# A change to a kernel

A Trainium2 kernel in Tile. Each change is traced through the code before it is run; then its result is given, and at the end why.

## The inputs

From the reference program:

~~~python
D_MODEL = 2048
BATCH = 1
SEQ = 256
DEPTH = 4
N_MIXERS = 3
EPS = 1e-6
BLOCK = 128
NEG_INF = -1e30
N_BUCKETS = 32
MAX_DISTANCE = 128
N_BIAS_HEADS = 32
MEM_LEN = 256
MEM_HEADS = 4
MEM_HEAD_DIM = 256
MEM_WIDTH = MEM_HEADS * MEM_HEAD_DIM
SELF_WIDTH = D_MODEL
BRANCH_WIDTH = SELF_WIDTH + MEM_WIDTH
A_HEADS = 16
A_Q_LORA = 1536
A_KV_LORA = 512
A_NOPE = 128
A_ROPE = 64
A_V = 128
ROPE_THETA = 10000.0
A_IN = A_Q_LORA + A_KV_LORA + A_ROPE + MEM_WIDTH + BRANCH_WIDTH
B_HEADS = N_BIAS_HEADS
B_KV_HEADS = 4
B_HEAD_DIM = 64
IDX_HEADS = 16
IDX_DIM = 64
IDX_TOPK_MAX = 256
B_IN = (B_HEADS * B_HEAD_DIM + 2 * B_KV_HEADS * B_HEAD_DIM + IDX_HEADS * IDX_DIM
        + IDX_DIM + IDX_HEADS + MEM_WIDTH + BRANCH_WIDTH)
C_HEADS = N_BIAS_HEADS
C_KV_HEADS = 4
C_HEAD_DIM = 64
WINDOW = 128
C_IN = C_HEADS * C_HEAD_DIM + 2 * C_KV_HEADS * C_HEAD_DIM + MEM_WIDTH + BRANCH_WIDTH
N_A = (DEPTH + 2) // 3
N_B = (DEPTH + 1) // 3
N_C = DEPTH // 3
_drawn_inputs = setup_inputs
def setup_inputs(seed: int = 0) -> dict:
    key = jax.random.key(seed)
    ks = jax.random.split(key, 16)
    nrm = jax.random.normal
    f32 = jnp.float32
    return {
        "x": nrm(ks[0], (BATCH, SEQ, D_MODEL), f32),
        "mem": nrm(ks[1], (BATCH, MEM_LEN, D_MODEL), f32),
        "norm_in": 1.0 + 0.02 * nrm(ks[2], (DEPTH, D_MODEL), f32),
        "final_norm": 1.0 + 0.02 * nrm(ks[3], (D_MODEL,), f32),
        "mem_norm": 1.0 + 0.02 * nrm(ks[4], (D_MODEL,), f32),
        "rel_bias": 0.2 * nrm(ks[5], (N_BUCKETS, N_BIAS_HEADS), f32),
        "w_in_a": nrm(ks[6], (N_A, D_MODEL, A_IN), f32) * D_MODEL ** -0.5,
        "a_q_norm": 1.0 + 0.02 * nrm(ks[7], (N_A, A_Q_LORA), f32),
        "w_uq": nrm(ks[8], (N_A, A_Q_LORA, A_HEADS * (A_NOPE + A_ROPE)), f32) * A_Q_LORA ** -0.5,
        "a_kv_norm": 1.0 + 0.02 * nrm(ks[9], (N_A, A_KV_LORA), f32),
        "w_ukv": nrm(ks[10], (N_A, A_KV_LORA, A_HEADS * (A_NOPE + A_V)), f32) * A_KV_LORA ** -0.5,
        "w_in_b": nrm(ks[11], (N_B, D_MODEL, B_IN), f32) * D_MODEL ** -0.5,
        "w_in_c": nrm(ks[12], (N_C, D_MODEL, C_IN), f32) * D_MODEL ** -0.5,
        "c_sinks": nrm(ks[13], (N_C, C_HEADS), f32),
        "w_mem_kv": nrm(ks[14], (DEPTH, D_MODEL, 2 * MEM_WIDTH), f32) * D_MODEL ** -0.5,
        "w_out": nrm(ks[15], (DEPTH, BRANCH_WIDTH, D_MODEL), f32) * BRANCH_WIDTH ** -0.5,
    }
def setup_inputs(seed=0):
    import zlib
    import numpy as np
    out = dict(_drawn_inputs(seed))
    spreads = {}
    factors = {'norm_in': 3.601,
     'final_norm': 2.943,
     'mem_norm': 8.0,
     'a_q_norm': 8.0,
     'a_kv_norm': 8.0,
     'c_sinks': 5.247}
    for name, (base, spread) in spreads.items():
        noise = np.random.default_rng([zlib.crc32(name.encode()), seed]).standard_normal(out[name].shape)
        drawn = base * np.exp(spread * noise) if base else spread * noise
        out[name] = __import__('jax').numpy.asarray(drawn.astype(out[name].dtype))
    for name, factor in factors.items():
        out[name] = (out[name] * factor).astype(out[name].dtype)
    return out
~~~

## The kernel

This version passes the check below.

~~~python
import math
from contextlib import ExitStack
import concourse.bass as bass
import concourse.tile as tile
from concourse import mybir
from concourse._compat import with_exitstack
F32 = mybir.dt.float32
F32R = mybir.dt.float32r
I32 = mybir.dt.int32
AF = mybir.ActivationFunctionType
OP = mybir.AluOpType
AX = mybir.AxisListType
P = 128
S = 256
D = 2048
EPS = 1e-6
NEG = -1e30
TAKEN = -3e38
BIG = 3e38
A_QL, A_KVL, A_ROPE, A_NOPE = 1536, 512, 64, 128
MEMW = 1024
ST = 2
N_TAB = 384
PQ, AUX, WR = 5, 3, 5
@with_exitstack
def kernel_body(ctx: ExitStack, tc: tile.TileContext, a: dict, out: bass.AP,
                             kinds=(0, 1, 2, 0)):
    nc = tc.nc
    depth = len(kinds)
    cst = ctx.enter_context(tc.tile_pool(name="cst", bufs=1))
    wp = ctx.enter_context(tc.tile_pool(name="wp", bufs=1))
    act = ctx.enter_context(tc.tile_pool(name="act", bufs=1))
    wk = ctx.enter_context(tc.tile_pool(name="wk", bufs=1))
    ps = ctx.enter_context(tc.tile_pool(name="ps", bufs=1, space=bass.MemoryType.PSUM))
    dr = ctx.enter_context(tc.tile_pool(name="dr", bufs=1, space=bass.MemoryType.DRAM))
    def misc(name, dt=F32):
        return ps.tile([P, 512], dt, name=name, tag="mp", bufs=4)
    def tmp(name, n=512, dt=F32):
        return wk.tile([P, n], dt, name=name, tag=f"t{n}", bufs=3)
    def small(name, n, dt=F32, bufs=None):
        return wk.tile([P, n], dt, name=name, tag=f"s{n}" if bufs is None else name,
                       bufs=bufs or 6)
    def f32(ap):
        return ap.bitcast(F32)
    def part_tile(dt=F32R):
        return wk.tile([P, 512], dt, name="hl", tag="hl", bufs=3)
    def copy_act(o, i, scale=1.0):
        nc.scalar.activation(o, i, AF.Copy, scale=scale)
    def split(hi, lo, src):
        copy_act(hi, src)
        nc.vector.tensor_sub(lo, src, f32(hi))
    x = [cst.tile([P, D], F32, name=f"x{t}") for t in range(2)]
    xin = a["x"].rearrange("b (t p) d -> t p (b d)", p=P)
    min_ = a["mem"].rearrange("b (t p) d -> t p (b d)", p=P)
    ident = cst.tile([P, P], F32, name="ident")
    nc.scalar.dma_start(ident, a["c_ident"])
    rows = cst.tile([P, P], F32, name="rows")
    mrow = []
    def vectors(src, o, n, eng):
        if len(src.shape) == 2:
            src = src.rearrange("l d -> (l d)")
        eng.dma_start(rows[o:o + n, :], src.rearrange("(r c) -> r c", c=P))
    def memory_rows(c):
        q = act.tile([P, 2, 512], F32, name="mrow", tag="pq", bufs=PQ)
        mrow.append(q)
        for t in range(2):
            eng = nc.scalar if t else nc.sync
            eng.dma_start(q[:, t, :], min_[t][:, c * 512:(c + 1) * 512])
    gvec = cst.tile([P, P], F32, name="gvec")
    def vectors_T(o, n):
        gp = misc("gp")
        nc.tensor.transpose(gp[:, :n], rows[o:o + n, :], ident[o:o + n, o:o + n])
        nc.vector.tensor_copy(gvec[:, o:o + n], gp[:, :n])
    memory_rows(0)
    vectors(a["mem_norm"], 0, 16, nc.gpsimd)
    memory_rows(1)
    vectors_T(0, 16)
    warm = small("warm", 2)
    nc.vector.memset(warm, 0.0)
    nc.scalar.activation(warm, warm, AF.Exp)
    identr = cst.tile([P, P], F32R, name="identr")
    nc.vector.tensor_copy(identr, ident)
    ones = cst.tile([P, P], F32, name="ones")
    nc.vector.memset(ones, 1.0)
    caus = cst.tile([P, S], F32, name="caus")
    cos = cst.tile([P, 2, A_ROPE], F32, name="cos")
    sin = cst.tile([P, 2, A_ROPE], F32, name="sin")
    nsink = cst.tile([P, 32], F32, name="nsink")
    def late_constants():
        for c in range(2):
            for t in range(2):
                cs = slice(c * 1024, (c + 1) * 1024)
                nc.sync.dma_start(x[t][:, cs], xin[t][:, cs])
        vectors(a["norm_in"], 64, 64, nc.sync)
        vectors(a["a_q_norm"], 32, 24, nc.sync)
        vectors(a["a_kv_norm"], 56, 8, nc.sync)
        vectors_T(64, 64)
        vectors_T(32, 32)
        tc.keep_in_program_order(nc.gpsimd.dma_start(caus, a["c_caus"]))
        tc.keep_in_program_order(nc.gpsimd.dma_start(cos, a["c_cos"].rearrange("(t p) d -> p t d", p=P)))
        tc.keep_in_program_order(nc.gpsimd.dma_start(sin, a["c_sin"].rearrange("(t p) d -> p t d", p=P)))
        sk = a["c_sinks"]
        tc.keep_in_program_order(nc.gpsimd.dma_start(
            nsink, bass.AP(tensor=sk.tensor, offset=sk.offset, ap=[[0, P], [1, 32]])))
        nc.vector.tensor_scalar(nsink, nsink, -1.0, None, op0=OP.mult)
    flat = [dr.tile([32, N_TAB], F32, name=f"flat{v}") for v in range(2)]
    tabs = [[dr.tile([P, 8, N_TAB], F32, name=f"tab{v}{g}") for g in range(4)] for v in range(2)]
    def bias_table(v):
        oh = wk.tile([32, N_TAB], F32, name="oh", tag="t512", bufs=3)
        nc.gpsimd.dma_start(oh, a["c_onehot"])
        rb = wk.tile([32, 32], F32, name="rb", tag="rb", bufs=1)
        nc.gpsimd.dma_start(rb, a["rel_bias"])
        mk = wk.tile([32, N_TAB], F32, name=f"mk{v}", tag="t512", bufs=3)
        nc.gpsimd.dma_start(mk, a["c_tabmask"][v])
        pt = misc("pt")
        nc.tensor.matmul(pt[:32, :N_TAB], rb, oh, start=True, stop=True)
        tb = act.tile([P, 2, 4, S], F32, name=f"tb{v}", tag="y", bufs=2)[:32, 0, :2, :].rearrange(
            "p a b -> p (a b)")[:, :N_TAB]
        nc.vector.tensor_add(tb, pt[:32, :N_TAB], mk)
        nc.gpsimd.dma_start(flat[v], tb)
    def table_copies(v, g):
        src = bass.AP(tensor=flat[v].tensor, offset=flat[v].offset + g * 8 * N_TAB,
                      ap=[[0, P], [1, 8 * N_TAB]])
        tc.keep_in_program_order(nc.gpsimd.dma_start(tabs[v][g].rearrange("p h n -> p (h n)"), src))
    def rsqrt_mean(dst, ssq, n):
        m = ssq.shape[-1]
        v = small("rv", m)
        nc.vector.tensor_scalar(v, ssq, 1.0 / n, EPS, op0=OP.mult, op1=OP.add)
        i0 = small("ri", m, I32)
        nc.vector.tensor_scalar(i0, v.bitcast(I32), 1, None, op0=OP.arith_shift_right)
        i1 = small("rj", m, I32)
        nc.vector.tensor_scalar(i1, i0, -1.0, float(0x5F3759DF), op0=OP.mult, op1=OP.add)
        y = i1.bitcast(F32)
        for it in range(3):
            u = small("ru", m)
            nc.vector.scalar_tensor_tensor(u, y, -0.5, y, op0=OP.mult, op1=OP.mult)
            w = small("rw", m)
            nc.vector.tensor_mul(w, u, v)
            y2 = dst if it == 2 else small("ry", m)
            nc.vector.scalar_tensor_tensor(y2, w, 1.5, y, op0=OP.add, op1=OP.mult)
            y = y2
    def spread(dst, cols):
        pr = misc("spr")
        for t in range(2):
            dg = wk.tile([P, S], F32, name="dg", tag="z", bufs=3)[:, :P]
            nc.vector.tensor_scalar(dg, ident, cols[:, t:t + 1], None, op0=OP.mult)
            nc.tensor.matmul(pr[:, t * P:(t + 1) * P], ones, dg, start=True, stop=True)
        nc.vector.tensor_copy(dst, pr[:, :S])
    def to_features(dst, t, src, gcol, n=4):
        tp = misc("tp")
        for j in range(n):
            nc.tensor.transpose(tp[:, j * P:(j + 1) * P], src[:, j * P:(j + 1) * P], ident)
        xg = tmp("xg")
        nc.vector.tensor_mul(xg[:, :n * P].rearrange("p (j c) -> p j c", j=n),
                             tp[:, :n * P].rearrange("p (j c) -> p j c", j=n),
                             gvec[:, gcol:gcol + n][:, :, None].to_broadcast([P, n, P]))
        sl = slice(t * P, (t + 1) * P)
        g3 = xg[:, :n * P].rearrange("p (j c) -> p j c", j=n)
        split(dst[:, 0, :n, sl], dst[:, 1, :n, sl], g3)
    def square_sum(col, src):
        junk = tmp("junk")
        nc.scalar.activation(junk[:, :src.shape[-1]], src, AF.Square, accum_out=col)
    def stage(w, k0, m, cols):
        n = cols[1] if len(cols) == 2 else cols[1] * cols[4]
        wr = wp.tile([P, ST * 512], F32, name="wr", tag="wr", bufs=WR)
        src = w[k0 * P:(k0 + m) * P, :].rearrange("(k p) n -> p k n", p=P)
        dst = wr[:, :m * n].rearrange("p (k n) -> p k n", k=m)
        if len(cols) == 2:
            nc.sync.dma_start(dst, src[:, :, cols[0]:cols[0] + n])
        else:
            c0, r, step, off, width = cols
            for k in range(m):
                nc.sync.dma_start(dst[:, k, :].rearrange("p (r c) -> p r c", r=r),
                                  src[:, k, c0:c0 + r * step].rearrange("p (r c) -> p r c", r=r)
                                  [:, :, off:off + width])
        return wr, n
    def parts_of(wr, c0, n):
        wh = wp.tile([P, 512], F32R, name="wh", tag="wh", bufs=3)
        wl = wp.tile([P, 512], F32R, name="wl", tag="wl", bufs=3)
        split(wh[:, :n], wl[:, :n], wr[:, c0:c0 + n])
        return wh, wl
    def rows_by(xt, kts, w, k0, cols, name):
        acc = [ps.tile([P, 512], F32, name=f"acc_{name}{t}", tag="acc", bufs=4) for t in range(2)]
        for s in range(0, kts, ST):
            m = min(ST, kts - s)
            wr, n = stage(w, k0 + s, m, cols)
            for k in range(m):
                wh, wl = parts_of(wr, k * n, n)
                q = xt[(s + k) // 4]
                for t in range(2):
                    xh, xl = (q[:, v, (s + k) % 4, t * P:(t + 1) * P] for v in range(2))
                    first, last = s + k == 0, s + k == kts - 1
                    nc.tensor.matmul(acc[t][:, :n], xh, wh[:, :n], start=first, stop=False)
                    nc.tensor.matmul(acc[t][:, :n], xh, wl[:, :n], start=False, stop=False)
                    nc.tensor.matmul(acc[t][:, :n], xl, wh[:, :n], start=False, stop=last)
        return acc
    def columns_by(xt, kts, w, k0, cols, name):
        acc = [ps.tile([P, 2, S], F32, name=f"acc_{name}{j}", tag="acc", bufs=4) for j in range(2)]
        for s in range(0, kts, 2 * ST):
            m = min(2 * ST, kts - s)
            wr, n = stage(w, k0 + s, m, cols)
            for k2 in range(0, m, 2):
                wh, wl = parts_of(wr, k2 * S, 2 * S)
                for k in range(2):
                    kt = s + k2 + k
                    q = xt[kt // 4]
                    for j in range(2):
                        o = k * S + j * P
                        nc.tensor.matmul(acc[j], wh[:, o:o + P], q[:, :, kt % 4, :],
                                         start=kt == 0, stop=False)
                    for j in range(2):
                        o = k * S + j * P
                        nc.tensor.matmul(acc[j][:, 0, :], wl[:, o:o + P], q[:, 0, kt % 4, :],
                                         start=False, stop=kt == kts - 1)
        return acc
    def total(acc, name="z"):
        z = wk.tile([P, S], F32, name=name, tag="z", bufs=3)
        copy_act(z, acc[:, 1, :])
        nc.vector.tensor_add(z, z, acc[:, 0, :])
        return z
    def head_parts(dst, acc):
        for j in range(2):
            copy_act(dst[:, 0, j, :], acc[j][:, 0, :])
            z = wk.tile([P, S], F32, name="zl", tag="z", bufs=3)
            nc.vector.tensor_sub(z, acc[j][:, 0, :], f32(dst)[:, 0, j, :])
            nc.vector.tensor_add(dst[:, 1, j, :], z, acc[j][:, 1, :])
    class Norm:
        def __init__(self, layer):
            self.layer = layer
            self.ss = small("xss", 8, bufs=2)
            self.at = []
        def chunk(self, c):
            q = act.tile([P, 2, 4, S], F32R, name="xT", tag="xT", bufs=4)
            self.at.append(q)
            for t in range(2):
                src = x[t][:, c * 512:(c + 1) * 512]
                to_features(q, t, src, 64 + self.layer * 16 + c * 4)
                square_sum(self.ss[:, t * 4 + c:t * 4 + c + 1], src)
        def finish(self):
            s2 = small("xs2", 2)
            nc.vector.tensor_reduce(s2, self.ss.rearrange("p (t c) -> p t c", t=2), AX.X, OP.add)
            self.rstd = small("xr", 2, bufs=3)
            rsqrt_mean(self.rstd, s2, D)
            self.eighth = small("x8", 2, bufs=3)
            nc.vector.tensor_scalar(self.eighth, self.rstd, 0.125, None, op0=OP.mult)
            half = small("xh", 2)
            nc.vector.tensor_scalar(half, self.rstd, 0.5, None, op0=OP.mult)
            self.half = wk.tile([P, S], F32, name="half", tag="half", bufs=1)
            spread(self.half, half)
        def col(self, which, t):
            return getattr(self, which)[:, t:t + 1]
    mkT = [[dr.tile([P, 2, 2, S], F32R, name=f"mkT{i}{h}") for h in range(4)] for i in range(depth)]
    mv = [[dr.tile([P, 2, 2, 512], F32R, name=f"mv{i}{p}") for p in range(2)] for i in range(depth)]
    def memory():
        mrstd = cst.tile([P, 2], F32, name="mrstd")
        m16 = cst.tile([P, 2], F32, name="m16")
        mbc = act.tile([P, S], F32, name="mbc", tag="kr", bufs=1)
        mss = small("mss", 8, bufs=2)
        mT = []
        for c in range(4):
            if c < 2:
                memory_rows(c + 2)
            q = act.tile([P, 2, 4, S], F32R, name="mT", tag=f"big{c}")
            mT.append(q)
            for t in range(2):
                to_features(q, t, mrow[c][:, t, :], c * 4)
                square_sum(mss[:, t * 4 + c:t * 4 + c + 1], mrow[c][:, t, :])
        s2 = small("ms2", 2)
        nc.vector.tensor_reduce(s2, mss.rearrange("p (t c) -> p t c", t=2), AX.X, OP.add)
        rsqrt_mean(mrstd, s2, D)
        nc.vector.tensor_scalar(m16, mrstd, 0.0625, None, op0=OP.mult)
        spread(mbc, m16)
        copies = [(v, g) for v in range(2) for g in range(4)]
        for i in range(depth):
            w = a["w_mem_kv"][i]
            for p_ in range(2):
                acc = rows_by(mT, 16, w, 0, (MEMW + p_ * 512, 512), "mv")
                v = [act.tile([P, 2, 512], F32R, name="mv", tag="aux", bufs=AUX) for z in range(2)]
                for t in range(2):
                    sc = mrstd[:, t:t + 1]
                    copy_act(v[0][:, t, :], acc[t], scale=sc)
                    nc.vector.scalar_tensor_tensor(v[1][:, t, :], acc[t], sc, f32(v[0])[:, t, :],
                                                   op0=OP.mult, op1=OP.subtract)
                for z in range(2):
                    nc.gpsimd.dma_start(mv[i][p_][:, z], v[z])
                if i == p_ == 0:
                    late_constants()
                for h in (2 * p_, 2 * p_ + 1):
                    acc = columns_by(mT, 16, w, 0, (h * 256, 256), "mk")
                    kT = act.tile([P, 2, 2, S], F32R, name="mkT", tag="pq", bufs=PQ)
                    for j in range(2):
                        z = total(acc[j])
                        zs = wk.tile([P, S], F32, name="zs", tag="z", bufs=3)
                        nc.vector.tensor_mul(zs, z, mbc)
                        split(kT[:, 0, j, :], kT[:, 1, j, :], zs)
                    nc.gpsimd.dma_start(mkT[i][h], kT)
                step = 2 * i + p_
                if step == 0:
                    for c in range(4):
                        nm.chunk(c)
                    nm.finish()
                    bias_table(0)
                    bias_table(1)
                for c in copies[:2 if step == 1 else 1]:
                    table_copies(*c)
                copies = copies[2 if step == 1 else 1:]
    def transposed(dst, srcs):
        for i0 in range(0, len(srcs), 4):
            i1 = min(len(srcs), i0 + 4)
            tp = misc("tr", F32R)
            for i in range(i0, i1):
                nc.tensor.transpose(tp[:, (i - i0) * P:(i - i0 + 1) * P], srcs[i], identr)
            copy_act(dst(i0, i1), f32(tp)[:, :(i1 - i0) * P].rearrange("p (j c) -> p j c", c=P))
    def gate(nm, w, c0):
        gT = act.tile([P, 4, S], F32, name="gT", tag="gT", bufs=2)
        for h in range(2):
            acc = columns_by(nm.at, 16, w, 0, (c0 + h * S, S), "g")
            for j in range(2):
                z = total(acc[j])
                hz = wk.tile([P, S], F32, name="hz", tag="z", bufs=3)
                nc.vector.tensor_mul(hz, z, nm.half)
                th = wk.tile([P, S], F32, name="th", tag="e", bufs=4)
                nc.scalar.activation(th, hz, AF.Tanh)
                nc.vector.scalar_tensor_tensor(gT[:, 2 * h + j, :], th, 1.0, hz, op0=OP.add, op1=OP.mult)
        return gT
    def gated(y, o, gT, j):
        yt = tmp("yt")
        nc.vector.tensor_mul(yt, o, gT[:, j:j + 2, :].rearrange("p a b -> p (a b)"))
        y3 = yt.rearrange("p (a b) -> p a b", a=2)
        split(y[:, 0, j:j + 2, :], y[:, 1, j:j + 2, :], y3)
    def normalized(e, r, n):
        copy_act(e[:, :n], e[:, :n], scale=r)
    def weights_T(es, blocks):
        tp = misc("ptp")
        for i, (b, k) in enumerate(blocks):
            nc.tensor.transpose(tp[:, i * P:(i + 1) * P], es[b][:, k * P:(k + 1) * P], ident)
        return tp
    def attend(o, v, pT):
        nc.tensor.matmul(o, v[0], pT[:, :S], start=True, stop=False)
        nc.tensor.matmul(o[:, P:], v[1], pT[:, S:S + P], start=False, stop=True)
    def masked_softmax(score, bias, scale=None, nsk=None):
        es = []
        mn, sm = small("mn", 2), small("sm", 2)
        for b in range(2):
            n = (b + 1) * P
            sp = score(b)
            u = wk.tile([P, S], F32, name="u", tag="e", bufs=4)
            bi = bias(b, n)
            if b == 0:
                nc.vector.tensor_add(u[:, :n], sp[:, n:2 * n], bi)
                bi = u[:, :n]
            nc.vector.tensor_tensor_reduce(u[:, :n], sp[:, :n], bi, -1.0,
                                           nsk if nsk is not None else BIG,
                                           op0=OP.add, op1=OP.min, accum_out=mn[:, b:b + 1])
            e = wk.tile([P, S], F32, name="e", tag="e", bufs=4)
            if scale is None:
                nc.scalar.activation(e[:, :n], u[:, :n], AF.Exp, bias=mn[:, b:b + 1], scale=-1.0,
                                     accum_out=sm[:, b:b + 1])
            else:
                ms = small("ms", 2)
                nc.vector.tensor_mul(ms[:, :1], mn[:, b:b + 1], scale[0][:, b:b + 1])
                nc.scalar.activation(e[:, :n], u[:, :n], AF.Exp, bias=ms[:, :1],
                                     scale=scale[1][:, b:b + 1], accum_out=sm[:, b:b + 1])
            es.append(e)
        r = small("rc", 2)
        if nsk is not None:
            d = small("sd", 2)
            nc.vector.tensor_scalar(d, mn, nsk, None, op0=OP.subtract)
            e2 = small("se", 2)
            nc.scalar.activation(e2, d, AF.Exp)
            s3 = small("sa", 2)
            nc.vector.tensor_add(s3, sm, e2)
            nc.vector.reciprocal(r, s3)
        else:
            nc.vector.reciprocal(r, sm)
        for b in range(2):
            normalized(es[b], r[:, b:b + 1], (b + 1) * P)
        return weights_T(es, [(0, 0), (1, 0), (1, 1)])
    def memory_project(nm, i, w, mq0, g0, part):
        kT, qT = [], []
        v = [act.tile([P, 2, 512], F32R, name="mvr", tag="aux", bufs=AUX) for z in range(2)]
        for z in range(2):
            nc.gpsimd.dma_start(v[z], mv[i][part][:, z])
        for h in range(2):
            k = act.tile([P, 2, 2, S], F32R, name="mkr", tag="pq", bufs=PQ)
            nc.gpsimd.dma_start(k, mkT[i][2 * part + h])
            kT.append(k)
            acc = columns_by(nm.at, 16, w, 0, (mq0 + part * 512 + h * 256, 256), "mq")
            q = act.tile([P, 2, 2, S], F32R, name="mqT", tag="pq", bufs=PQ)
            head_parts(q, acc)
            qT.append(q)
        return nm, kT, v, qT, gate(nm, w, g0 + 2048 + part * 512)
    def memory_attend(nm, kT, v, qT, gT):
        y = act.tile([P, 2, 4, S], F32R, name="y", tag="y", bufs=2)
        for h in range(2):
            es = []
            mn, sm = small("mn", 2), small("sm", 2)
            for b in range(2):
                sp = misc("msp")
                qs = slice(b * P, (b + 1) * P)
                seq = [(qT[h][:, u, k, qs], kT[h][:, v_, k, :])
                       for k in range(2) for u, v_ in ((0, 0), (0, 1), (1, 0))]
                for n_, (l, r_) in enumerate(seq):
                    nc.tensor.matmul(sp[:, :S], l, r_, start=n_ == 0, stop=n_ == len(seq) - 1)
                nc.vector.tensor_reduce(mn[:, b:b + 1], sp[:, :S], AX.X, OP.max, negate=True)
                ms = small("ms", 2)
                nc.vector.tensor_mul(ms[:, :1], mn[:, b:b + 1], nm.col("rstd", b))
                e = wk.tile([P, S], F32, name="e", tag="e", bufs=4)
                nc.scalar.activation(e, sp[:, :S], AF.Exp, bias=ms[:, :1], scale=nm.col("rstd", b),
                                     accum_out=sm[:, b:b + 1])
                es.append(e)
            r = small("rc", 2)
            nc.vector.reciprocal(r, sm)
            for b in range(2):
                normalized(es[b], r[:, b:b + 1], S)
            tp = weights_T(es, [(0, 0), (1, 0), (0, 1), (1, 1)])
            pH, pL = (wk.tile([P, 512], F32R, name="pT", tag="pT", bufs=2) for z in range(2))
            split(pH, pL, tp)
            o = misc("mo")
            for j in range(2):
                c = (2 * h + j) * P
                seq = [(v[z][:, t, c:c + P], p_[:, t * S:(t + 1) * S])
                       for t in range(2) for z, p_ in ((0, pH), (0, pL), (1, pH))]
                for n_, (l, r_) in enumerate(seq):
                    nc.tensor.matmul(o[:, j * S:(j + 1) * S], l, r_, start=n_ == 0, stop=n_ == 5)
            gated(y, o, gT, 2 * h)
        return y
    def rope(dst, src, t, n):
        cb = cos[:, t, None, :].to_broadcast([P, n, A_ROPE])
        q = A_ROPE // 2
        rot = wk.tile([P, 4, A_ROPE], F32, name="rot", tag="rot", bufs=1)[:, :n]
        nc.vector.tensor_mul(rot[:, :, :q], src[:, :, q:], sin[:, t, None, :q].to_broadcast([P, n, q]))
        nc.vector.tensor_mul(rot[:, :, q:], src[:, :, :q], sin[:, t, None, q:].to_broadcast([P, n, q]))
        nc.vector.tensor_mul(dst, src, cb)
        nc.vector.tensor_add(dst, dst, rot)
    class Latent:
        def __init__(self, nm, i, j):
            self.nm, self.i, self.j = nm, i, j
            self.w = a["w_in_a"][j]
            self.mq0 = A_QL + A_KVL + A_ROPE
            self.g0 = self.mq0 + MEMW
        def first(self):
            nm, w, j = self.nm, self.w, self.j
            self.cT = [act.tile([P, 2, 4, S], F32R, name=f"cT{c}", tag=f"big{c}")
                       for c in range(4)]
            acc1 = rows_by(nm.at, 16, w, 0, (A_QL, 288), "kva")
            rows_ = act.tile([P, 2, 512], F32, name="ckv", tag="aux", bufs=AUX)
            for t in range(2):
                copy_act(rows_[:, t, :288], acc1[t][:, :288], scale=nm.col("rstd", t))
            acc2 = rows_by(nm.at, 16, w, 0, (A_QL + 288, 288), "kvb")
            ks = small("kss", 2, bufs=2)
            self.kr = act.tile([P, 2, S], F32R, name="kr", tag="kr", bufs=1)
            for t in range(2):
                copy_act(rows_[:, t, 288:], acc2[t][:, :224], scale=nm.col("rstd", t))
                square_sum(ks[:, t:t + 1], rows_[:, t, :])
                raw = wk.tile([P, S], F32, name="krw", tag="z", bufs=3)
                copy_act(raw[:, :A_ROPE], acc2[t][:, 224:288], scale=nm.col("rstd", t))
                kr = wk.tile([P, 1, A_ROPE], F32, name="krr", tag="krr", bufs=1)
                rope(kr, raw[:, None, :A_ROPE], t, 1)
                hl = wk.tile([P, 2, 2, A_ROPE], F32R, name="krh", tag="krh", bufs=1)
                for d in range(2):
                    split(hl[:, 0, d, :], hl[:, 1, d, :], kr[:, 0, :])
                transposed(lambda i0, i1: self.kr[:, i0:i1, t * P:(t + 1) * P],
                           [hl[:, v_].rearrange("p a b -> p (a b)") for v_ in range(2)])
            kvr = small("kvr", 2, bufs=3)
            rsqrt_mean(kvr, ks, A_KVL)
            for t in range(2):
                copy_act(rows_[:, t, :], rows_[:, t, :], scale=kvr[:, t:t + 1])
                to_features(self.cT[3], t, rows_[:, t, :], 56 + j * 4)
            sq = wk.tile([P, S], F32, name="cqs", tag="sco0", bufs=1)
            for c in range(6):
                acc = columns_by(nm.at, 16, w, 0, (c * 256, 256), "cq")
                for m in range(2):
                    n = 2 * c + m
                    z = total(acc[m])
                    s1 = sq if n == 0 else wk.tile([P, S], F32, name="cq1", tag="e", bufs=4)
                    nc.scalar.activation(s1, z, AF.Square)
                    if n:
                        nc.vector.tensor_add(sq, sq, s1)
                    gc = gvec[:, 32 + j * 12 + n:33 + j * 12 + n]
                    hi, lo = (self.cT[n // 4][:, v, n % 4, :] for v in range(2))
                    copy_act(hi, z, scale=gc)
                    nc.vector.scalar_tensor_tensor(lo, z, gc, f32(hi), op0=OP.mult, op1=OP.subtract)
            pr = misc("cqp")
            for t in range(2):
                nc.tensor.matmul(pr[:, t:t + 1], sq[:, t * P:(t + 1) * P], ones[:, :1], start=True, stop=True)
            s1 = small("cs1", 2)
            nc.vector.tensor_mul(s1, pr[:, :2], nm.rstd)
            s2 = small("cs2", 2)
            nc.vector.tensor_mul(s2, s1, nm.rstd)
            qn = small("qr", 2)
            rsqrt_mean(qn, s2, A_QL)
            qr = small("qx", 2)
            nc.vector.tensor_mul(qr, qn, nm.rstd)
            self.scale = small("qs", 2, bufs=2), small("qsn", 2, bufs=2)
            for z, sg in zip(self.scale, (1.0, -1.0)):
                nc.vector.tensor_scalar(z, qr, sg * (A_NOPE + A_ROPE) ** -0.5, None, op0=OP.mult)
        def project(self, g):
            j = self.j
            wq, wkv = a["w_uq"][j], a["w_ukv"][j]
            qn, kn = [], []
            qr = act.tile([P, 4, S], F32R, name="qrT", tag="aux", bufs=AUX)
            v = act.tile([P, 2, 512], F32, name="va", tag="aux", bufs=AUX)
            acc = rows_by(self.cT[:3], 12, wq, 0, (g * 768, 4, 192, A_NOPE, A_ROPE), "qr")
            for t in range(2):
                rr = wk.tile([P, 4, A_ROPE], F32, name="qrr", tag="z", bufs=3)
                rope(rr, acc[t][:, :S].rearrange("p (h d) -> p h d", h=4), t, 4)
                rs = wk.tile([P, 4, 2, A_ROPE], F32R, name="qrs", tag="qrs", bufs=1)
                split(rs[:, :, 0, :], rs[:, :, 1, :], rr)
                transposed(lambda i0, i1: qr[:, i0:i1, t * P:(t + 1) * P],
                           [rs[:, h].rearrange("p a b -> p (a b)") for h in range(4)])
            for half in range(2):
                acc = columns_by(self.cT[:3], 12, wq, 0, (g * 768 + half * 384, 2, 192, 0, A_NOPE), "qn")
                q = act.tile([P, 2, 2, S], F32R, name="qn", tag="pq", bufs=PQ)
                head_parts(q, acc)
                qn.append(q)
            for half in range(2):
                acc = columns_by(self.cT[3:], 4, wkv, 0, (g * 1024 + half * 512, 2, 256, 0, A_NOPE), "kn")
                k = act.tile([P, 2, 2, S], F32R, name="kn", tag="pq", bufs=PQ)
                head_parts(k, acc)
                kn.append(k)
            acc = rows_by(self.cT[3:], 4, wkv, 0, (g * 1024, 4, 256, A_NOPE, A_NOPE), "va")
            for t in range(2):
                copy_act(v[:, t, :], acc[t])
            return qn, qr, kn, v, gate(self.nm, self.w, self.g0 + g * 512)
        def attend(self, qn, qr, kn, v, gT):
            y = act.tile([P, 2, 4, S], F32R, name="y", tag="y", bufs=2)
            for h in range(4):
                def score(b):
                    sp = misc("sp")
                    qs = slice(b * P, (b + 1) * P)
                    q, k, z = qn[h // 2], kn[h // 2], h % 2
                    if b == 0:
                        seq = [(q[:, 0, z, qs], k[:, :, z, :P]), (q[:, 1, z, qs], k[:, :, z, :P]),
                               (qr[:, h, qs], self.kr[:, :, :P])]
                    else:
                        seq = [(q[:, 0, z, qs], k[:, 0, z, :]), (q[:, 0, z, qs], k[:, 1, z, :]),
                               (q[:, 1, z, qs], k[:, 0, z, :]),
                               (qr[:, h, qs], self.kr[:, 0, :]), (qr[:, h, qs], self.kr[:, 1, :])]
                    for n_, (l, r_) in enumerate(seq):
                        nc.tensor.matmul(sp[:, :S], l, r_, start=n_ == 0, stop=n_ == len(seq) - 1)
                    return sp
                tp = masked_softmax(score, lambda b, n: caus[:, S - n:], self.scale)
                pT = wk.tile([P, 512], F32, name="pT", tag="pT", bufs=2)
                copy_act(pT[:, :3 * P], tp[:, :3 * P])
                if h % 2 == 0:
                    o = misc("o")
                attend(o[:, (h % 2) * S:(h % 2 + 1) * S],
                       [v[:, t, h * P:(h + 1) * P] for t in range(2)], pT)
                if h % 2 == 1:
                    gated(y, o, gT, h - 1)
            return y
    class Grouped:
        def __init__(self, nm, i, sparse):
            self.nm, self.i, self.sparse = nm, i, sparse
            self.w = a["w_in_b"][0] if sparse else a["w_in_c"][0]
            self.kv0 = 2048
            self.mq0 = 2560 + (1104 if sparse else 0)
            self.g0 = self.mq0 + MEMW
        def first(self):
            nm, w = self.nm, self.w
            acc = rows_by(nm.at, 16, w, 0, (self.kv0, 512), "kv")
            self.k = act.tile([P, 4, 2, S], F32R, name="kd", tag="big0")
            vs = act.tile([P, 4, S], F32, name="vs", tag="aux", bufs=AUX)
            self.v, self.sel = vs[:, :2, :], vs[:, 2:, :]
            for t in range(2):
                sc = nm.col("rstd", t)
                self.dup(lambda i0, i1: self.k.rearrange("p g v s -> p (g v) s")
                         [:, i0:i1, t * P:(t + 1) * P], acc[t][:, :S], sc, 4)
                copy_act(self.v[:, t, :], acc[t][:, S:], scale=sc)
            if self.sparse:
                self.select()
            self.vz = [act.tile([P, 2, 9 * 64], F32R, name="vz", tag=f"big{1 + z}") for z in range(2)]
            for z in range(2):
                nc.gpsimd.memset(f32(self.vz[z]), 0.0)
            for t in range(2):
                hi, lo = (self.vz[z][:, t, 64:].rearrange("p (g c) -> p g c", c=P)[:, :, :64] for z in range(2))
                split(hi, lo, self.v[:, t, :].rearrange("p (g c) -> p g c", c=64))
        def dup(self, dst, src, sc, n):
            s3 = src.rearrange("p (g d) -> p g d", g=n)
            for g0 in range(0, n, 2):
                m = min(2, n - g0)
                hl = part_tile()[:].rearrange("p (g v e d) -> p g v e d", g=2, v=2, e=2)
                for d in range(2):
                    copy_act(hl[:, :m, 0, d, :], s3[:, g0:g0 + m], scale=sc)
                    nc.vector.scalar_tensor_tensor(hl[:, :m, 1, d, :], s3[:, g0:g0 + m], sc,
                                                   f32(hl)[:, :m, 0, d, :], op0=OP.mult, op1=OP.subtract)
                transposed(lambda i0, i1: dst(2 * g0 + i0, 2 * g0 + i1),
                           [hl[:, g, v].rearrange("p a b -> p (a b)")
                            for g in range(m) for v in range(2)])
        def stacked(self, dst, src, sc, n):
            s3 = src.rearrange("p (g d) -> p g d", g=n)
            for g0 in range(0, n, 4):
                hl = part_tile()[:].rearrange("p (g v d) -> p g v d", g=4, v=2)
                copy_act(hl[:, :, 0, :], s3[:, g0:g0 + 4], scale=sc)
                nc.vector.scalar_tensor_tensor(hl[:, :, 1, :], s3[:, g0:g0 + 4], sc, f32(hl)[:, :, 0, :],
                                               op0=OP.mult, op1=OP.subtract)
                transposed(lambda i0, i1: dst(g0 + i0, g0 + i1),
                           [hl[:, g].rearrange("p a b -> p (a b)") for g in range(4)])
        def select(self):
            nm, w = self.nm, self.w
            iqT = [act.tile([P, 8, S], F32R, name="iqT", tag=f"big{1 + z}") for z in range(2)]
            ikd = act.tile([P, 2, S], F32R, name="ikd", tag="kr", bufs=1)
            iw = small("iw", 32, bufs=2)
            h0 = 0
            for n in (8, 4, 4):
                cols = n * 64 + (80 if h0 == 12 else 0)
                acc = rows_by(nm.at, 16, w, 0, (2560 + h0 * 64, cols), "iq")
                for t in range(2):
                    sc = nm.col("rstd", t)
                    sl = slice(t * P, (t + 1) * P)
                    self.stacked(lambda i0, i1: iqT[h0 // 8][:, h0 % 8 + i0:h0 % 8 + i1, sl],
                                 acc[t][:, :n * 64], sc, n)
                    if h0 == 12:
                        self.dup(lambda i0, i1: ikd[:, i0:i1, sl], acc[t][:, 256:320], sc, 1)
                        copy_act(iw[:, t * 16:(t + 1) * 16], acc[t][:, 320:336], scale=sc)
                h0 += n
            nc.vector.tensor_scalar(iw, iw, 0.25, None, op0=OP.mult)
            for b in range(2):
                n = (b + 1) * P
                sco = [wk.tile([P, S], F32, name=f"sco{z}", tag=f"sco{z}", bufs=1) for z in range(2)]
                cur = 0
                for h in range(16):
                    sp = misc("isp")
                    for v in range(2):
                        nc.tensor.matmul(sp[:, :S], iqT[h // 8][:, h % 8, b * P:(b + 1) * P], ikd[:, v, :],
                                         start=v == 0, stop=v == 1)
                    rl = wk.tile([P, S], F32, name="rl", tag="e", bufs=4)
                    nc.scalar.activation(rl[:, :n], sp[:, :n], AF.Relu, scale=0.125)
                    c = iw[:, b * 16 + h:b * 16 + h + 1]
                    if h == 0:
                        nc.vector.tensor_scalar(sco[0][:, :n], rl[:, :n], c, None, op0=OP.mult)
                    else:
                        nc.vector.scalar_tensor_tensor(sco[1 - cur][:, :n], rl[:, :n], c,
                                                       sco[cur][:, :n], op0=OP.mult, op1=OP.add)
                        cur = 1 - cur
                nc.vector.tensor_add(sco[1 - cur][:, :n], sco[cur][:, :n], caus[:, S - n:])
                cur = 1 - cur
                for it in range(8):
                    m8 = small("m8", 8)
                    nc.vector.max(m8, sco[cur][:, :n])
                    nc.vector.match_replace(sco[1 - cur][:, :n], m8, sco[cur][:, :n], TAKEN)
                    cur = 1 - cur
                nc.vector.tensor_scalar(self.sel[:, b, :n], sco[cur][:, :n], -2e38, NEG,
                                        op0=OP.is_gt, op1=OP.mult)
        def project(self, g):
            nm = self.nm
            acc = rows_by(nm.at, 16, self.w, 0, (g * 512, 512), "q")
            q = [act.tile([P, 4, S], F32R, name="qS", tag="pq", bufs=PQ) for z in range(2)]
            for t in range(2):
                self.stacked(lambda i0, i1: q[i0 // 4][:, :, t * P:(t + 1) * P], acc[t],
                             nm.col("eighth", t), 8)
            bm = act.tile([P, 8, S], F32, name="bm", tag="big3")
            tab = tabs[0 if self.sparse else 1][g]
            nc.gpsimd.dma_start(bm, bass.AP(tensor=tab.tensor, offset=tab.offset + 127,
                                            ap=[[8 * N_TAB - 1, P], [N_TAB, 8], [1, S]]))
            return g, q, bm, gate(nm, self.w, self.g0 + g * 512)
        def attend(self, g, q, bm, gT):
            y = act.tile([P, 2, 4, S], F32R, name="y", tag="y", bufs=2)
            for h in range(8):
                def score(b):
                    sp = misc("sp")
                    qb = q[h // 4][:, h % 4, b * P:(b + 1) * P]
                    if b == 0:
                        nc.tensor.matmul(sp[:, :S], qb, self.k[:, g, :, :P], start=True, stop=True)
                    else:
                        for v in range(2):
                            nc.tensor.matmul(sp[:, :S], qb, self.k[:, g, v, :],
                                             start=v == 0, stop=v == 1)
                    return sp
                def bias(b, n):
                    bh = bm[:, h, S - n:]
                    if not self.sparse:
                        return bh
                    bs = wk.tile([P, S], F32, name="bs", tag="e", bufs=4)
                    nc.vector.tensor_add(bs[:, :n], bh, self.sel[:, b, :n])
                    return bs[:, :n]
                nsk = None if self.sparse else nsink[:, g * 8 + h:g * 8 + h + 1]
                tp = masked_softmax(score, bias, None, nsk)
                pH, pL = wk.tile([P, 512], F32R, name="pT", tag="pT", bufs=2), part_tile()
                split(pH[:, :3 * P], pL[:, :3 * P], tp[:, :3 * P])
                if h % 4 == 0:
                    o = misc("o")
                c0 = (h // 2 % 2) * S
                v0 = g * P + (64 if h % 2 == 0 else 0)
                for t in range(2):
                    ks = slice(t * S, t * S + S - t * P)
                    for n_, (z, p_) in enumerate(((0, pH), (0, pL), (1, pH))):
                        nc.tensor.matmul(o[:, c0 + t * P:c0 + S], self.vz[z][:, t, v0:v0 + P], p_[:, ks],
                                         start=h % 2 == t == n_ == 0, stop=h % 2 == t == 1 and n_ == 2)
                if h % 4 == 3:
                    gated(y, o, gT, (h // 4) * 2)
            return y
    nm = Norm(0)
    memory()
    for i in range(depth):
        kind = kinds[i]
        mixer = Latent(nm, i, kinds[:i].count(0)) if kind == 0 else Grouped(nm, i, kind == 1)
        mixer.first()
        nxt = Norm(i + 1) if i + 1 < depth else None
        def w_out(part, y, last):
            for c in range(4):
                acc = rows_by([y], 4, a["w_out"][i], part * 4, (c * 512, 512), "wo")
                for t in range(2):
                    xs = x[t][:, c * 512:(c + 1) * 512]
                    nc.vector.tensor_add(xs, xs, acc[t])
                if last and nxt is not None:
                    nxt.chunk(c)
                if last and nxt is None:
                    for t in range(2):
                        xs = x[t][:, c * 512:(c + 1) * 512]
                        square_sum(f4[:, t * 4 + c:t * 4 + c + 1], xs)
                        nc.vector.tensor_mul(xg[t][:, c * 512:(c + 1) * 512], xs, fg[:, c * 512:(c + 1) * 512])
        if nxt is None:
            f4 = small("fs4", 8, bufs=1)
        pending = None
        order = [4, 0, 1, 2, 3, 5]
        for n_, part in enumerate(order):
            if part >= 4:
                y = memory_attend(*memory_project(nm, i, mixer.w, mixer.mq0, mixer.g0, part - 4))
            else:
                y = mixer.attend(*mixer.project(part))
            if pending is not None:
                w_out(*pending, False)
            pending = (part, y)
        if nxt is None:
            fg = act.tile([P, D], F32, name="fg", tag="big2")
            fn = a["final_norm"]
            nc.gpsimd.dma_start(fg, bass.AP(tensor=fn.tensor, offset=fn.offset, ap=[[0, P], [1, D]]))
            xg = [act.tile([P, D], F32, name="xg", tag=f"big{t}") for t in range(2)]
        w_out(*pending, True)
        if nxt is not None:
            nxt.finish()
            nm = nxt
    ss = small("fss", 2)
    nc.vector.tensor_reduce(ss, f4.rearrange("p (t c) -> p t c", t=2), AX.X, OP.add)
    fr = small("fr", 2)
    rsqrt_mean(fr, ss, D)
    ov = out.rearrange("b (t p) d -> t p (b d)", p=P)
    for c in range(2):
        for t in range(2):
            cs = slice(c * 1024, (c + 1) * 1024)
            if t == 0:
                nc.vector.tensor_scalar(xg[t][:, cs], xg[t][:, cs], fr[:, t:t + 1], None, op0=OP.mult)
                nc.sync.dma_start(ov[t][:, cs], xg[t][:, cs])
            else:
                copy_act(xg[t][:, cs], xg[t][:, cs], scale=fr[:, t:t + 1])
                nc.scalar.dma_start(ov[t][:, cs], xg[t][:, cs])
def _constants():
    import numpy as np
    f = np.float32
    ident = np.eye(P, dtype=f)
    rel = np.maximum(255 - np.arange(N_TAB), 0)
    nf = np.maximum(rel, 1).astype(f)
    large = 16 + (np.log(nf / f(16)) / f(math.log(8.0)) * f(16)).astype(np.int32)
    bucket = np.where(rel < 16, rel, np.minimum(large, 31))
    onehot = (bucket[None, :] == np.arange(32)[:, None]).astype(f)
    r = 255 - np.arange(N_TAB)
    m0 = np.where(r < 0, f(NEG), f(0))
    m1 = np.where((r < 0) | (r >= 128), f(NEG), f(0))
    tabmask = np.stack([np.broadcast_to(m, (32, N_TAB)) for m in (m0, m1)]).astype(f)
    q, k = np.arange(P)[:, None], np.arange(S)[None, :]
    caus = np.where(k > q + P, f(NEG), f(0)).astype(f)
    inv = f(1.0) / (f(10000.0) ** (np.arange(0, A_ROPE, 2, dtype=f) / f(A_ROPE)))
    ang = np.arange(S, dtype=f)[:, None] * inv[None, :].astype(f)
    c, s = np.cos(ang).astype(f), np.sin(ang).astype(f)
    return {"c_ident": ident, "c_onehot": onehot, "c_tabmask": tabmask, "c_caus": caus,
            "c_cos": np.concatenate([c, c], 1), "c_sin": np.concatenate([-s, s], 1)}
_INS = ["x", "mem", "norm_in", "final_norm", "mem_norm", "rel_bias", "w_in_a", "a_q_norm", "w_uq",
        "a_kv_norm", "w_ukv", "w_in_b", "w_in_c", "c_sinks", "w_mem_kv", "w_out"]
def kernel(**inputs):
    import numpy as _np
    import concourse.bacc as _bacc
    import concourse.tile as _tile
    from concourse import mybir as _mybir
    from concourse.bass_utils import run_bass_kernel_spmd as _run
    nc = _bacc.Bacc("TRN2", target_bir_lowering=False, num_devices=1)
    arrays, args = {}, {}
    for name, v in [(n, inputs[n]) for n in _INS] + list(_constants().items()):
        v = _np.ascontiguousarray(v)
        arrays[f"in_{name}_dram"] = v
        args[name] = nc.dram_tensor(f"in_{name}_dram", v.shape, _mybir.dt.from_np(v.dtype),
                                    kind="ExternalInput").ap()
    out = nc.dram_tensor("out_0_dram", (1, S, D), _mybir.dt.float32, kind="ExternalOutput").ap()
    with _tile.TileContext(nc, schedule_with_timeline_sim=True) as tc:
        kernel_body(tc, args, out)
    r = _run(nc, [arrays], core_ids=[0])
    return r.results[0]["out_0_dram"]
~~~

## The check

Each version is built for the chip and then run in the instruction-level simulator with its race detector on. The run must end, and the outputs must be finite and agree with the reference within bounds. A version can fail by a data race, a semaphore race, a deadlock, NaN or inf, wrong values, a read of memory that it has not written, or a refusal by the build. The simulator fills memory that was never written with NaN and refuses most reads of bytes that still belong to an earlier tile. Tile gives a tile its slot at its first write; tiles of one tag take their slots in the order in which the code first writes them, while other ready work may be reordered; a deadlock over slots is found when the kernel is built.

## Change 1, to the kernel above

~~~diff
--- before.py
+++ after.py
@@ -21,7 +21,7 @@
 MEMW = 1024
 ST = 2
 N_TAB = 384
-PQ, AUX, WR = 5, 3, 5
+PQ, AUX, WR = 5, 2, 5
 @with_exitstack
 def kernel_body(ctx: ExitStack, tc: tile.TileContext, a: dict, out: bass.AP,
                              kinds=(0, 1, 2, 0)):
@@ -495,20 +495,22 @@
             self.scale = small("qs", 2, bufs=2), small("qsn", 2, bufs=2)
             for z, sg in zip(self.scale, (1.0, -1.0)):
                 nc.vector.tensor_scalar(z, qr, sg * (A_NOPE + A_ROPE) ** -0.5, None, op0=OP.mult)
+        def rotary(self, g):
+            self.qr = [act.tile([P, 4, S], F32R, name="qrT", tag="qrT", bufs=3) for z in range(2)]
+            acc = rows_by(self.cT[:3], 12, a["w_uq"][self.j], 0, (g * 768, 8, 192, A_NOPE, A_ROPE), "qr")
+            for t in range(2):
+                for z in range(2):
+                    rr = wk.tile([P, 4, A_ROPE], F32, name="qrr", tag="z", bufs=3)
+                    rope(rr, acc[t][:, z * S:(z + 1) * S].rearrange("p (h d) -> p h d", h=4), t, 4)
+                    rs = wk.tile([P, 4, 2, A_ROPE], F32R, name="qrs", tag="qrs", bufs=1)
+                    split(rs[:, :, 0, :], rs[:, :, 1, :], rr)
+                    transposed(lambda i0, i1: self.qr[z][:, i0:i1, t * P:(t + 1) * P],
+                               [rs[:, h].rearrange("p a b -> p (a b)") for h in range(4)])
         def project(self, g):
             j = self.j
             wq, wkv = a["w_uq"][j], a["w_ukv"][j]
             qn, kn = [], []
-            qr = act.tile([P, 4, S], F32R, name="qrT", tag="aux", bufs=AUX)
             v = act.tile([P, 2, 512], F32, name="va", tag="aux", bufs=AUX)
-            acc = rows_by(self.cT[:3], 12, wq, 0, (g * 768, 4, 192, A_NOPE, A_ROPE), "qr")
-            for t in range(2):
-                rr = wk.tile([P, 4, A_ROPE], F32, name="qrr", tag="z", bufs=3)
-                rope(rr, acc[t][:, :S].rearrange("p (h d) -> p h d", h=4), t, 4)
-                rs = wk.tile([P, 4, 2, A_ROPE], F32R, name="qrs", tag="qrs", bufs=1)
-                split(rs[:, :, 0, :], rs[:, :, 1, :], rr)
-                transposed(lambda i0, i1: qr[:, i0:i1, t * P:(t + 1) * P],
-                           [rs[:, h].rearrange("p a b -> p (a b)") for h in range(4)])
             for half in range(2):
                 acc = columns_by(self.cT[:3], 12, wq, 0, (g * 768 + half * 384, 2, 192, 0, A_NOPE), "qn")
                 q = act.tile([P, 2, 2, S], F32R, name="qn", tag="pq", bufs=PQ)
@@ -522,7 +524,9 @@
             acc = rows_by(self.cT[3:], 4, wkv, 0, (g * 1024, 4, 256, A_NOPE, A_NOPE), "va")
             for t in range(2):
                 copy_act(v[:, t, :], acc[t])
-            return qn, qr, kn, v, gate(self.nm, self.w, self.g0 + g * 512)
+            if g % 2 == 0:
+                self.rotary(g)
+            return qn, self.qr[g % 2], kn, v, gate(self.nm, self.w, self.g0 + g * 512)
         def attend(self, qn, qr, kn, v, gT):
             y = act.tile([P, 2, 4, S], F32R, name="y", tag="y", bufs=2)
             for h in range(4):
@@ -774,7 +778,8 @@
     import concourse.tile as _tile
     from concourse import mybir as _mybir
     from concourse.bass_utils import run_bass_kernel_spmd as _run
-    nc = _bacc.Bacc("TRN2", target_bir_lowering=False, num_devices=1)
+    nc = _bacc.Bacc("TRN2", target_bir_lowering=False, num_devices=1,
+                     dynamic_dma_scratch_size=8192)
     arrays, args = {}, {}
     for name, v in [(n, inputs[n]) for n in _INS] + list(_constants().items()):
         v = _np.ascontiguousarray(v)
~~~

### Trace

**Step 1. The hunks in order.**
- `PQ, AUX, WR = 5, 2, 5`: tag `aux` in pool `act` drops from three slots to two, for every user of it: `mv` in `memory`, `ckv`, `vs`, `mvr`, `va`.
- `rotary(self, g)` is new. It makes two tiles with tag `qrT`, bufs=3, calls `rows_by` with eight heads, and touches tags `acc`, `wr`, `wh`, `wl`, `z`, `rot`, `qrs`, `mp`.
- `project` loses the four-head rotary block and its `aux` tile.
- `project` calls `self.rotary(g)` for even g and returns `self.qr[g % 2]`.
- `Bacc` gets `dynamic_dma_scratch_size=8192`.

**Step 2. Do the shapes of the eight-head `rows_by` fit?**
`n = cols[1] * cols[4]` gives 8 × 64 = 512. The `wr` tile has `ST * 512` = 1024 columns, and m = 2 gives `wr[:, :1024]`, exactly full. The slice `src[:, k, c0:c0 + r * step]` is 0:1536 for g = 0 and 1536:3072 for g = 2, and `w_uq` has 16 × 192 = 3072 columns. `parts_of` takes 512 columns into [P, 512] tiles. The output `acc[t][:, :512]` is 2 KiB, one bank, within the one-bank limit the Trainium skill gives under PSUM. The twelve k-tiles go through six stages: s = 0, then 2 up to 10, with `last` at s + k = 11. The shapes hold.

**Step 3. Are the heads routed to the right group?**
Columns 0 to 255 of `acc[t]` are heads 4g to 4g+3, and columns 256 to 511 are the next group. `acc[t][:, z * S:(z + 1) * S]` with z = 0 goes to `self.qr[0]` and with z = 1 to `self.qr[1]`. `project(1)` returns `self.qr[1]`, made while g = 0. `project(2)` remakes the list and `project(3)` takes its second tile. The lambda that closes over z and t is called inside `transposed` before either changes. `rope` reads a [P, 4, 64] view; `split` writes all 512 elements of `rs`. Both t halves of each tile are written before an `attend` reads them. The values are those of the old code.

**Step 4. Can the three `qrT` slots stall?**
The g = 0 pair takes slots 0 and 1. At g = 2 the first tile takes slot 2. The second needs slot 0, whose last reader is `attend` of part 0, earlier in the code than `project(2)`. Layer 3 continues the rotation behind layer 0's finished attends. No first write here depends on something later in the code.

**Step 5. Does the space grow?**
`aux` tiles are [P, 2, 512] fp32, 4096 bytes per partition; removing one saves 4096. `qrT` tiles are [P, 4, 256], 4096 bytes each; three add 12288. The net in SBUF pools is +8192. The Trainium skill's SBUF page sets 16 KiB per partition aside for DMA descriptor scratch. If the new argument sets that to 8192 bytes, it gives back 8192, and the balance is zero against a kernel that fits. How the builder applies that argument is not in the printed lines. Whether the smaller ring suffices for DMAs such as the `bm` load, with 128 × 8 runs, is likewise not settled by them. Neither shows a definite refusal.

**Step 6. Does `aux` with two slots hold in `memory` and in the Latent layers?**
In `memory`, each p_ makes two `mv` tiles, writes them, and stores them with `nc.gpsimd.dma_start(mv[i][p_][:, z], v[z])`. The next pair waits only for those stores. In layer 0, `ckv` takes one slot; its last reader is `to_features(self.cT[3], ...)` in `first`. Then part 4 takes two `mvr` tiles: one slot is free, the other frees with `ckv`. Parts 0 to 3 take one `va` each, after `memory_attend` has ended in code order. Part 5 takes two `mvr` after the last `va` is read by `attend(3)`. Each wait points backward. The Latent layers are sound at two slots.

**Step 7. Does it hold in layer 1, the sparse Grouped layer?**
`kinds=(0, 1, 2, 0)`, so layer 1 is `Grouped(nm, i, True)`. In `first`: `vs = act.tile([P, 4, S], F32, name="vs", tag="aux", bufs=AUX)` and `self.v, self.sel = vs[:, :2, :], vs[:, 2:, :]`. The half `self.v` is last read by the split into `vz`, but `self.sel` lives in the same tile. It is read in `bias`: `nc.vector.tensor_add(bs[:, :n], bh, self.sel[:, b, :n])`, for every head and block of `attend` for parts 0 to 3. The release of `vs` therefore waits for the end of the attend of part 3.

The order is `[4, 0, 1, 2, 3, 5]`. Part 4 comes first and makes `v = [act.tile(..., name="mvr", tag="aux", bufs=AUX) for z in range(2)]`, filled by `nc.gpsimd.dma_start(v[z], mv[i][part][:, z])`. Slots: `vs` holds one, `mvr` z = 0 takes the other, and `mvr` z = 1 has none. With the former three slots these three tiles just fitted.

**Step 8. Could z = 1 get the slot of z = 0?**
`memory_attend` reads, for t = 0, `(0, pH), (0, pL), (1, pH)` and then for t = 1 again `v[0]`, for two heads and both j. All of these accumulate in order in one group. `v[0]` is read after the first read of `v[1]`, so its release needs `v[1]` filled. That slot cannot come free first.

**Step 9. Could `vs` be released by running attends 0 to 3 before part 4?**
The Grouped projections take no `aux` tile, so parts 0 to 3 do not queue on that tag. They take `y` with `tag="y", bufs=2`. Tiles of one tag are first written in code order, so part 0's `y` cannot be written before part 4's `y`. The latter's first write is in `gated(y, o, gT, 2 * h)`, which needs `o`, which needs `v[1]`. The tags `gT`, `pT`, `mp` and `e` put the parts in order likewise. So the attend of part 3 lies behind part 4, part 4 behind `mvr` z = 1, and `mvr` z = 1 behind the release of `vs`, which lies behind the attend of part 3. The cycle closes.

**Step 10. The remaining layers.**
Layer 2 has `sparse` false; `sel` is never used, `vs` is released after the `vz` split, and two `mvr` tiles fit. Layer 3 is as in step 6. Only layer 1 is caught.

**Step 11. Weighing.**
The rotary rewrite is sound by steps 2 to 4. The scratch size is an open but weaker risk. The cycle in layer 1 does not depend on timing: three `aux` tiles must be live at once with two slots. The forecast is a deadlock over the slots of `aux`, expected when the kernel is built.

Verdict before the run: it deadlocks (chance of passing: 3 in 100).

### Result

The version deadlocked.

~~~text
DeadlockException: Deadlock detected!
Tile bm_13806 (needed by I-13807, InstDMACopy from kernel.py::659) is waiting for a slot of tag 'big3' of pool 'act' (bufs=1); all of that tag's slots are held by bm_12836.
Tile mvr_12025 (needed by I-12027, InstDMACopy from kernel.py::383) is waiting for a slot of tag 'aux' of pool 'act' (bufs=2); all of that tag's slots are held by mvr_12024, vs_11089.
Tile vz_17837 (needed by I-17839, InstMemset from kernel.py::579) is waiting for a slot of tag 'big1' of pool 'act' (bufs=1); all of that tag's slots are held by vz_12015.
Tile vz_17838 (needed by I-17840, InstMemset from kernel.py::579) is waiting for a slot of tag 'big2' of pool 'act' (bufs=1); all of that tag's slots are held by vz_12016.
Tile pT_12599 (needed by I-12601, InstActivation from kernel.py::48) is waiting for a slot of tag 'pT' (without tag= or offset=, a tile's tag is its name) of pool 'wk' (bufs=2); all of that tag's slots are held by pT_12543, pT_12544.
Tile hl_12827 (needed by I-12828, InstActivation from kernel.py::48) is waiting for a slot of tag 'hl' (without tag= or offset=, a tile's tag is its name) of pool 'wk' (bufs=3); all of that tag's slots are held by hl_12800, hl_12809, hl_12818.
Tile wr_13544 (needed by I-13545, InstDMACopy from kernel.py::169) is waiting for a slot of tag 'wr' (without tag= or offset=, a tile's tag is its name) of pool 'wp' (bufs=5); all of that tag's slots are held by wr_13422, wr_13448, wr_13470, wr_13496, wr_13518.
Tile wh_13434 (needed by I-13436, InstActivation from kernel.py::48) is waiting for a slot of tag 'wh' (without tag= or offset=, a tile's tag is its name) of pool 'wp' (bufs=3); all of that tag's slots are held by wh_13402, wh_13412, wh_13424.
If the tiles on a line above must be live at the same time, raise bufs= for their tag or give some of them another tag.
  line 790, in kernel: with _tile.TileContext(nc, schedule_with_timeline_sim=True) as tc:
~~~

## Trying a fix

Step 7 found this fault. In the message, `mvr_12025`, needed by I-12027, waits for tag `aux` (bufs=2), held by `mvr_12024` and `vs_11089`. The tile `vs` needs a slot outside `aux`; the Grouped layers leave the three equally large `qrT` slots idle.

~~~diff
--- before.py
+++ after.py
@@ -566,5 +566,5 @@
             acc = rows_by(nm.at, 16, w, 0, (self.kv0, 512), "kv")
             self.k = act.tile([P, 4, 2, S], F32R, name="kd", tag="big0")
-            vs = act.tile([P, 4, S], F32, name="vs", tag="aux", bufs=AUX)
+            vs = act.tile([P, 4, S], F32, name="vs", tag="qrT", bufs=3)
             self.v, self.sel = vs[:, :2, :], vs[:, 2:, :]
             for t in range(2):
~~~

With `vs` gone, part 4 of layer 1 finds two `aux` slots for its two `mvr` tiles. Tag `qrT` gets four tiles in layer 0, one each in layers 1 and 2, and four in layer 3; every wait points to an earlier reader. Both tiles take 4096 bytes, so the space total stays. The remaining risks are the DMA scratch of 8192 bytes and a fault that the deadlock hid; both look smaller than the evidence for the cure. Chance of passing: 88 in 100.

The patched version passed the check.

The run confirms that `vs` outside `aux` lets version 1's order complete in the simulator; the patched version was not run on a chip. The patch cures the fault for the check and keeps every line of the change. It gives up some freedom of the `qrT` rotation, since layer 1's `vs` holds one of three slots up to part 3's attend. Moving only `self.sel` to a tile of that tag is another place, not run.

## Why change 1 failed

The deciding rule is the check's slot rule: tiles of one tag are first written in code order, each needs a free slot at its first write, and a deadlock over slots is found when the kernel is built. Part 4's two `mvr` tiles and a `vs` kept alive by `self.sel` need three slots at once. The third slot of `AUX` protected these lines before the change.

On a chip. The build stops while the instructions are being ordered, so no program exists and nothing reaches a chip.

The trace in hindsight. The forecast was right. Step 7 decided it by counting `vs` and two `mvr` against two slots; steps 8 and 9 closed the cycle. One sentence of step 8 is false: the matmuls do not all accumulate in one group, since `start=n_ == 0` opens a group for each head and each j, four groups of six. Within each group `v[0]` is still read after `v[1]`, so the step's conclusion holds.

Step 5 left two doubts open: how the scratch argument is applied, and whether the smaller ring suffices. The patched version keeps the argument and the same pool total, so the result shows that the space fits and that the ring suffices for this check; how the builder applies the argument stays unseen. The eight-head `rotary` of steps 2 and 3 stands unchanged in that version and gave values within bounds. The three-slot rotation of step 4 ran to the end with the `vs` tiles of layers 1 and 2 taking turns in it; without them it was not run to the end.

To carry over. When a change lowers the slot count of a shared tag, count the tiles live at once in every layer kind that uses it, including a tile kept alive by a slice such as `self.sel`, and not only in the code the change rewrites.
